# A change to a kernel

A Trainium2 kernel in raw Bass. Each change is traced through the code before it is run; then its result is given, and at the end why.

## The inputs

From the reference program:

~~~python
D_MODEL = 2048
BATCH = 1
SEQ = 256
DEPTH = 1
CTX_LEN = 256
GRID_W = 64
ATTN_HEADS = 8
ATTN_HEAD_DIM = 64
ATTN_VALUE_DIM = 2 * ATTN_HEAD_DIM
ATTN_WIDTH = ATTN_HEADS * ATTN_VALUE_DIM
QK_WIDTH = 2 * ATTN_HEADS * ATTN_HEAD_DIM
ROPE_THETA = 10000.0
Q_BLOCK = 128
POOL_WINDOWS = (2, 4, 8, 16)
POOL_GROUPS = len(POOL_WINDOWS)
POOL_WIDTH = D_MODEL // 2
POOL_GROUP_DIM = POOL_WIDTH // POOL_GROUPS
N_BRANCHES = 2
D_FF = 4 * D_MODEL
EPS = 1e-6
Q_OFF = 0
K_OFF = Q_OFF + QK_WIDTH
V_OFF = K_OFF + QK_WIDTH
P_OFF = V_OFF + ATTN_WIDTH
G_OFF = P_OFF + POOL_WIDTH
IN_WIDTH = G_OFF + N_BRANCHES * D_MODEL
DEPTH_2 = 2
N_MIXERS = 3
HEAD_DIM = 64
ROPE_DIM = HEAD_DIM // 4
ROPE_THETA_2 = 500000.0
NORM_EPS = 1e-5
A_HEADS = D_MODEL // HEAD_DIM
A_KV_HEADS = A_HEADS // 8
A_GROUP = A_HEADS // A_KV_HEADS
A_WIDTH = A_HEADS * HEAD_DIM
A_KV_WIDTH = A_KV_HEADS * HEAD_DIM
A_IN = 2 * A_WIDTH + 2 * A_KV_WIDTH
A_WINDOW = 128
A_QBLOCK = 128
B_HEADS = D_MODEL // HEAD_DIM
def setup_inputs(seed=0):
    out = dict(first_inputs(seed))
    for name, value in second_inputs(seed + 1).items():
        if name != "x":
            out[name + "_2"] = value
    return out
def setup_inputs(seed=0):
    import zlib
    import numpy as np
    out = dict(_drawn_inputs(seed))
    spreads = {}
    factors = {'q_norm_w': 4.414,
     'k_norm_w': 3.638,
     'lambda_q1': 8.0,
     'lambda_q2': 3.935,
     'norm_w_2': 8.0,
     'final_norm_w_2': 2.784,
     'a_sinks_2': 8.0,
     'b_cmp_k_pos_2': 8.0,
     'b_cmp_k_w1_2': 3.632,
     'b_cmp_k_w2_2': 3.637,
     'b_cmp_v_pos_2': 6.603}
    for name, (base, spread) in spreads.items():
        noise = np.random.default_rng([zlib.crc32(name.encode()), seed]).standard_normal(out[name].shape)
        drawn = base * np.exp(spread * noise) if base else spread * noise
        out[name] = __import__('jax').numpy.asarray(drawn.astype(out[name].dtype))
    for name, factor in factors.items():
        out[name] = (out[name] * factor).astype(out[name].dtype)
    return out
~~~

## The kernel

This version passes the check below. Parts that the changes do not touch are left out, as marked.

~~~python
from contextlib import ExitStack
import concourse.bass as bass
import concourse.mybir as mybir
import numpy as np
F32, F32R, I32 = mybir.dt.float32, mybir.dt.float32r, mybir.dt.int32
ACT = mybir.ActivationFunctionType
ALU = mybir.AluOpType
AX = mybir.AxisListType
P = 128
D = 2048
KT = D // P
NW = 512
UK = 4
L = 256
T = L // P
HEADS1, VD = 8, 128
# ... lines 17 to 26 left out
PHASES = [("front", 32, 48), ("att", 32, 8), ("up", 16, 8), ("wo", 16, 4),
          ("mlp", 128, 48), ("a_in", 20, 5), ("a_z", 16, 4), ("a_out", 16, 4), ("b_att", 29, 8), ("b_z", 16, 4),
          ("b_out", 16, 4)]
UNIT, GROUP = {}, {}
UNITS = _g = 0
for _name, _nu, _ng in PHASES:
    UNIT[_name], GROUP[_name] = UNITS, _g
    UNITS, _g = UNITS + _nu, _g + _ng
FRONT = [("u", 0), ("u", 1), ("k", 0), ("k", 1), ("q", 0), ("q", 1), ("v", 0), ("v", 1)]
FRONT_COLS = {"q": 0, "k": W1, "v": 2 * W1, "u": 3 * W1}
# ... lines 37 to 55 stand in the diff
for _e in range(4):
    for _i in CONDITIONS_MLP:
        LOADED_BEHIND[UNIT["mlp"] + 16 * _e + _i] += ["sum"]
LOADS = CONDITIONS_FIRST * ["mod"]
for _u in range(UNITS):
    LOADS += ["plain"] + LOADED_BEHIND[_u]
LOAD_OF_UNIT = [n for n, kind in enumerate(LOADS) if kind == "plain"]
LOAD_OF_COND = [n for n, kind in enumerate(LOADS) if kind == "mod"]
LOAD_OF_SUM = [n for n, kind in enumerate(LOADS) if kind == "sum"]
# ... lines 65 to 81 left out
V_NORM1, V_NORM2, V_NORM_A, V_NORM_B, V_POOL, V_SUBLN, V_KPOS, V_VPOS, V_END = 0, 16, 32, 48, 64, 72, 73, 89, 105
STEPS = {0: ("turn", "b_kc"), 2: ("hidden", 0), 4: ("turn_hidden", 0), 5: ("out", 0), 6: ("turn", "b_vc"),
         7: ("turn", "b_q0"), 8: ("hidden", 1), 9: ("turn", "b_q1"), 10: ("turn_hidden", 1), 11: ("out", 1),
         12: ("turn", "b_ks"), 13: ("norm", 1), 14: ("turn", "b_kw"), 15: ("turn", "b_q2")}
def plus(base, step, i):
    return base if i is None else base + step * i
def dit_kernel(nc, a, out):
    ctx = ExitStack()
    sb = lambda n, s, d=F32: ctx.enter_context(nc.sbuf_tensor(n, s, d))
    sem = lambda n: ctx.enter_context(nc.semaphore(n))
    v3 = lambda ap, n: ap.rearrange("p (t n) -> p t n", n=n)
    raw = sb("raw", [P, 4, UK, NW])
    whi = sb("whi", [P, 2, UK, NW], F32R)
    wlo = sb("wlo", [P, 2, UK, NW], F32R)
    xhi = sb("xhi", [P, KT, L], F32R)
    xlo = sb("xlo", [P, KT, L], F32R)
    with nc.sbuf_tensor("hhi", [P, 8, L], F32R) as hhi, nc.sbuf_tensor("hlo", [P, 8, L], F32R) as hlo:
        pass
    qkv = sb("qkv", [P, 10240])
    with nc.sbuf_tensor("front", [P, 8192], F32), nc.sbuf_tensor("ghi", [P, KT, L], F32R) as ghi, \
            nc.sbuf_tensor("glo", [P, KT, L], F32R) as glo:
# ... lines 103 to 106 left out
    arena = sb("arena", [P, 16384])
    res, rows, big = arena[:, 0:4096], arena[:, 4096:8192], arena[:, 8192:16384]
    res3, rows3 = v3(res, D), v3(rows, D)
    ident = sb("ident", [P, P])
    cols1 = sb("cols1", [P, P])
    cols2 = sb("cols2", [P, V_END])
    modcol = sb("modcol", [P, 64])
    scale_x, shift_x = sb("scale_x", [P, KT]), sb("shift_x", [P, KT])
    sel = sb("sel", [P, P + 2])
    tab = sb("tab", [P, 768])
    sinks = sb("sinks", [P, 32])
    silu_c = sb("silu_c", [P, 2, KT])
# ... lines 119 to 128 left out
    qkw = v3(big[:, 2560:2688], HD)
    qkws = v3(big[:, 2688:2816], HD)
    rcos, rsin = v3(big[:, 2816:3200], HD), v3(big[:, 3200:3584], HD)
# ... lines 132 to 138 stand in the diff
    u_rows = v3(big[:, 6144:8192], W1)
    front_out = {("q", 0): qk6[:, 0:2], ("k", 0): qk6[:, 2:4], ("k", 1): qk6[:, 4:6], ("v", 0): v1[:, 0:2], ("v", 1): v1[:, 2:4],
                 ("u", 0): u_rows}
    gates = v3(big, 2 * D)
    dT = v3(res[:, 2048:4096], L)
    cflat = sb("cflat", [P, 2 * KT + 30])
# ... lines 145 to 150 stand in the diff
    probT = rows[:, 1792:2304]
    slab2 = v3(rows[:, 3072:3840], P)
    slab = v3(rows[:, 1024:1792], P)
    slabT = rows[:, 2304:3072]
    orow, osq = v3(rows[:, 3840:4096], VD), sb("osq", [P, VD])[:, :]
    upa, upb = v3(res[:, 0:1024], NW), v3(res[:, 1024:2048], NW)
    yacc = v3(big[:, 0:4096], D)
    gated_out = v3(qkv[:, 0:1024], NW)
    cond_sum, ones = qkv[:, 4096:6144], sel[:, 0:P]
    mix_tile = lambda kt: 2 * (kt // 4) + kt % 2 + 8 * (kt % 4 // 2)
    ga_b, gm_b = qkv[:, 4096:6144], qkv[:, 6144:8192]
    gate_sum = (qkv[:, 8192:8704], qkv[:, 8832:9344])
# ... lines 163 to 167 left out
    norm, norm_q, norm_half = (silu_c[:, 0, 8 + T * n:8 + T * n + T] for n in range(3))
    sq_part = silu_c[:, 1, 8:16].rearrange("p (t n) -> p t n", t=T)
    mean_o, rstd_o = silu_c[:, 0, 14:15], silu_c[:, 0, 15:16]
    rope_t = [qkv[:, 9472 + 128 * n:9472 + 128 * (n + 1)] for n in range(4)]
    kv_a = v3(qkv[:, 0:1024], NW)
    items = lambda x, n: x.rearrange("p (c u n) -> p c u n", c=2, u=2)[:, :, :, 0:n]
    queries_of = lambda x: x.rearrange("p (g t j n) -> p g t j n", g=KVG, t=T, j=4)
    kT_a, qT_a = qkv[:, 1024:2048], qkv[:, 2048:6144]
    kv6 = v3(qkv[:, 0:3072], 1536)
    qT_b, kTs, kTw = qkv[:, 3072:7168], qkv[:, 7168:8192], qkv[:, 8192:9216]
    kc_pair = cols1[:, 0:KVG * 2 * NC].rearrange("p (g c n) -> p g c n", g=KVG, c=2)
# ... lines 179 to 182 left out
    ATTN["a"].update(
        qT=queries_of(qT_a), kT=(kT_a, kT_a), gate=qkv[:, 6144:7168], half=4 * [qkv[:, 7168:8192]], norm=qkv[:, 9216:9472],
        norm_w=qkv[:, 7168:7424].rearrange("p (t n) -> p t n", t=T),
        prob=[rows[:, 1040 * n:1040 * (n + 1)] for n in range(2)], probT=(rows[:, 2080:3104], qkv[:, 8192:9216]),
# ... lines 187 to 189 left out
    ATTN["b"].update(
        qT=queries_of(qT_b), kT=(kTs, kTw), gate=qkv[:, 9216:10240], half=half_b, norm=tab[:, 384:640],
# ... lines 192 to 199 left out
    w2c = qkv[:, 9216:9472].rearrange("p (w k n) -> p w k n", w=2, k=2)
    hx, hy, hz = (z2[0:60, 0, 256 * n:256 * (n + 1)] for n in range(3))
    hT, hT_wide = v3(z2[:, 0, 768:888], 60), v3(z2[:, 1, 0:960], 480)
    gT = qkv[:, 9984:10240]
# ... lines 204 to 206 left out
    fin_w, fin_junk = qkv[:, 3072:5120], v3(qkv[:, 5120:9216], D)
    acc = ctx.enter_context(nc.psum_tensor("acc", [P, 4, NW], F32))
    turn = ctx.enter_context(nc.psum_tensor("turn", [P, 2, NW], F32))
    aux = ctx.enter_context(nc.psum_tensor("aux", [P, 2, NW], F32))
# ... lines 211 to 218 left out
    act_chain, dve_chain = sem("act_chain"), sem("dve_chain")
# ... lines 220 to 226 left out
    cond_ready, lam_done, sin_arg, sin_done = sem("cond_ready"), sem("lam_done"), sem("sin_arg"), sem("sin_done")
# ... lines 228 to 233 left out
    cond_summed, norm_columns, norm_taken = sem("cond_summed"), sem("norm_columns"), sem("norm_taken")
    y_done, y_ready, head_turned, headT_ready, up_hi, up_ready = (sem(n) for n in (
        "y_done", "y_ready", "head_turned", "headT_ready", "up_hi", "up_ready"))
# ... lines 237 to 256 left out
        b, rows = FRONT_PRODUCTS[p // 12][p % 12]
# ... lines 258 to 261 left out
        b, rows = FRONT_PRODUCTS[quarter][n]
# ... lines 263 to 267 left out
    def chained(eng, signal):
        count = [0, 0]
        def link(ins, i=None):
            count[0] += 1
            ins.then_inc(signal, 1)
            eng.wait_ge(signal, plus(count[0], count[1], i))
        def looped(per, turns):
            count[1] = per
            start = count[0]
            def end():
                assert count[0] - start == per, (count[0] - start, per)
                count[0], count[1] = start + per * turns, 0
            return end
# ... lines 281 to 283 left out
    def _(sp):
        count = {"load": 0, "plain": 0, "mod": 0, "sum": 0}
        def load(kind, src, narrow=False):
# ... lines 287 to 289 left out
            if n >= 4:
# ... lines 291 to 295 left out
                else:
                    sp.wait_ge(cond_summed, before.count("sum"))
# ... lines 298 to 359 left out
        for t, half, through, n in ((0, 0, final_act, 1), (0, 1, final_act, 2), (1, 0, final_dve, 1), (1, 1, final_act, 3)):
# ... lines 361 to 365 left out
    def _(pool):
        pool.memset(neghalf[:, :], -0.5).then_inc(half_set, 1)
        first = [
# ... lines 369 to 426 left out
        at = ATTN["a"]
# ... lines 428 to 454 left out
    def _(act):
        for signal in (head_sq, exp1):
            act.sem_inc(signal, 1)
        link, looped = chained(act, act_chain)
        def split_halves(first, n, i=None, per=0, loads=0):
            loads = loads or per
            for k, half in ((h // 2, h % 2) for h in range(first, first + n)):
                if k < UNITS:
                    n = LOAD_OF_UNIT[k]
                    if half == 0:
                        act.wait_ge(raw_in[n % 4], plus(16 * (n // 4 + 1), 4 * loads, i))
                    if k >= 2:
                        act.wait_ge(units_used, plus(2 * k - 3 + half, 2 * per, i))
                    on = slice(half * UK // 2, (half + 1) * UK // 2)
                    act.activation(whi[:, k % 2, on], raw[:, n % 4, on], ACT.Copy).then_inc(hi_ready, 1)
        def split(u, n, i=None, per=0, loads=0):
            split_halves(2 * u, 2 * n, i, per, loads)
        def group_done(last, i=None, per=0):
            act.wait_ge(units_used, plus(2 * last + 2, 2 * per, i))
# ... lines 474 to 500 left out
        act.activation(cols1[:, 96:128], aux[:, 0, 0:32], ACT.Copy).then_inc(cols_ready, 1)
        act.wait_ge(cols_ready, 1)
        act.activation(silu_c[:, :, :].rearrange("p c k -> p (c k)"), cols1[:, 96:128], ACT.Silu).then_inc(silu_exp, 1)
# ... lines 504 to 510 left out
        def copy_front_condition(m):
            act.wait_ge(cond_used, 4 * m + 4)
            act.wait_ge(modcol_ready, 1 + m)
            act.activation(modrow1, aux[:, 0, :], ACT.Copy).then_inc(modrow_ready, 1)
        def front_build(n):
# ... lines 516 to 519 left out
            act.wait_ge(cond_ready, quarter + 1)
# ... lines 521 to 535 left out
        act.activation(cols1[:, 0:96], turn[:, 0, 0:96], ACT.Copy)
        act.activation(cols2[:, :], turn[:, 0, P:P + V_END], ACT.Copy).then_inc(cols_ready, 1)
# ... lines 538 to 580 left out
        u0, g0 = UNIT["att"], GROUP["att"]
        def copy_pool(g):
            act.wait_ge(y_done, g + 1)
            for d in range(2):
                ins = act.activation(dT[:, 2 * g + d, :], acc[:, 3, d * L:(d + 1) * L], ACT.Copy,
                                     scale=cols2[:, V_POOL + 2 * g + d:V_POOL + 2 * g + d + 1])
            ins.then_inc(y_ready, 1)
        def copy_head(h):
            act.wait_ge(head_turned, h + 1)
            act.activation(heads[:, h, :], aux[:, 1, 256:512], ACT.Copy, scale=cols2[:, V_SUBLN:V_SUBLN + 1]).then_inc(headT_ready, 1)
        def round_up(g):
            src = dT[:, 2 * g:2 * g + 2, :] if g < 4 else heads[:, 2 * g - 8:2 * g - 6, :]
            act.wait_ge(units_used, 2 * (UNIT["up"] - 4 + 2 * (g // 4) + 1) + 2)
            if g < 4:
                act.wait_ge(y_ready, g + 1)
# ... lines 596 to 598 left out
        for h in range(HEADS1):
# ... lines 600 to 607 left out
            def copy_probs(t):
                act.wait_ge(attn_turned, plus(t + 1, T, h))
                act.activation(probT, aux[:, 0, :], ACT.Copy).then_inc(attnT_ready, 1)
# ... lines 611 to 636 stand in the diff
        round_up(7)
        def build_mix(i):
            for g in (2 * i, 2 * i + 1):
                build(BUILD["mix"] + g, mix_tile(2 * g), ghi, lambda k: 0.5)
        u0 = UNIT["up"]
# ... lines 642 to 646 left out
        def squares(n, group, junk, tiles=range(T)):
            cols = slice(n * NW, (n + 1) * NW)
            for t in tiles:
                if len(tiles) == 1 and t == 0:
# ... lines 651 to 655 left out
        def build_rows(g, t, k, dst):
# ... lines 657 to 659 left out
            for n in range(4):
                on = slice(n * P, (n + 1) * P)
                ins = act.activation(mtmp[:, g % 2, on], turn[:, g % 2, on], ACT.Identity, scale=scale_x[:, k + n:k + n + 1],
                                     bias=shift_x[:, k + n:k + n + 1])
            link(ins)
            act.activation(dst[:, k:k + 4, t * P:(t + 1) * P], v3(mtmp[:, g % 2, :], P), ACT.Copy).then_inc(hi_rounded, 1)
        for n in range(4):
# ... lines 667 to 670 left out
            if n < 3:
                squares(n, GROUP["wo"] + n, rows3)
        u0 = 2 * UNIT["mlp"]
        squares(3, GROUP["wo"] + 3, rows3, (0,))
# ... lines 675 to 677 left out
        squares(3, GROUP["wo"] + 3, rows3, (1,))
# ... lines 679 to 682 left out
        for g in range(4, 8):
            build(BUILD["mlp"] + g, 2 * g, xhi, lambda k: scale_x[:, k:k + 1], lambda k: shift_x[:, k:k + 1])
            if g < 6:
                split_halves(u0 + g, 1)
        def quarter(e, u0, b0, loads=16):
            def relu(n):
                group_done(u0 + 4 * n + 3, e, 16)
# ... lines 690 to 727 left out
        def copy_norm(n, at):
            act.wait_ge(norm_turned, n + 1)
            act.activation(at["norm"], aux[:, 1, 0:L], ACT.Copy).then_inc(norm_copied, 1)
        u0 = UNIT["a_in"]
        for g in range(5):
# ... lines 733 to 746 left out
            if g == 0:
                act.wait_ge(norm_ready, 1)
                scaled(kv_a, banks(0), ACT.Copy, norm).then_inc(acc_freed, 1)
            else:
                scaled(q2[:, :, (g - 1) * NW:g * NW], banks(g), ACT.Copy, norm_q).then_inc(acc_freed, 1)
        def attention(name):
# ... lines 753 to 755 left out
            first = 2 * UNIT[at["z"]]
# ... lines 757 to 810 left out
        u0, g0 = UNIT["b_att"], GROUP["b_att"]
        for n in range(4):
# ... lines 813 to 823 left out
            if n < 3:
                scaled(kv6[:, :, n * NW:(n + 1) * NW], banks(g0 + n), ACT.Copy, norm).then_inc(acc_freed, 1)
            else:
                act.activation(gT, banks(g0 + 3)[:, 0, 0:L], ACT.Copy).then_inc(gT_ready, 1)
        def step(kind, n):
# ... lines 829 to 832 left out
            elif kind == "hidden":
                act.wait_ge(hid_ready, n + 1)
                act.activation(hx, aux[0:60, 0, 0:256], ACT.Copy).then_inc(gelu_x, 1)
                act.wait_ge(gelu_arg, n + 1)
                act.activation(hy, hy, ACT.Tanh, scale=0.7978845608028654).then_inc(gelu_tanh, 1)
            elif kind == "turn_hidden":
                act.wait_ge(hT_turned, n + 1)
                if n == 0:
                    act.activation(hT, v3(aux[:, 1, 0:120], 60), ACT.Copy).then_inc(hT_ready, 1)
# ... lines 842 to 847 left out
            elif kind == "out":
# ... lines 849 to 854 left out
                else:
                    act.activation(v_all, aux[0:HG * NC, 0, 0:256], ACT.Copy).then_inc(cmp_stored, 1)
        for u in range(16):
            split(u0 + 13 + u + 2, 1)
            if u == 0:
                act.wait_ge(gates_turned, 1)
                scaled(gate_b, v3(banks(g0 + 3)[:, 1, 0:L], P)[:, :, 0:B_GATES], ACT.Sigmoid, norm).then_inc(acc_freed, 1)
# ... lines 862 to 879 left out
    def _(dve):
        dve.sem_inc(modcol_taken, 1)
        link, looped = chained(dve, dve_chain)
        bc = lambda ap, shape: ap.to_broadcast(shape)
        def split_halves(first, n, i=None, per=0):
            for k, half in ((h // 2, h % 2) for h in range(first, first + n)):
                if k < UNITS:
                    on = slice(half * UK // 2, (half + 1) * UK // 2)
                    dve.wait_ge(hi_ready, plus(2 * k + 1 + half, 2 * per, i))
                    dve.tensor_tensor(wlo[:, k % 2, on], raw[:, LOAD_OF_UNIT[k] % 4, on], whi[:, k % 2, on].bitcast(F32), ALU.subtract)\
                       .then_inc(lo_ready, 1)
        def split(u, n, i=None, per=0):
            split_halves(2 * u, 2 * n, i, per)
        def group_done(last, i=None, per=0):
            dve.wait_ge(units_used, plus(2 * last + 2, 2 * per, i))
# ... lines 895 to 909 left out
        def left_operand_of_conditions():
            sc = silu_c[:, :, :].rearrange("p c k -> p k c")
            dve.memset(cflat[:, 2 * KT:], 0.0).then_inc(modw_ready, 1)
            dve.tensor_copy(cvec, sc).then_inc(modw_ready, 1)
        def mean_of_blocks(t, sums, eps):
            dve.wait_ge(sumsq_ready, sums)
            link(dve.tensor_reduce(mean[:, t:t + 1], sq_part[:, t:t + 1], AX.X, ALU.add))
            dve.tensor_scalar(mean[:, t:t + 1], mean[:, t:t + 1], 1.0 / D, eps, ALU.mult, ALU.add).then_inc(mean_ready, 1)
        dve.wait_ge(silu_exp, 1)
        left_operand_of_conditions()
        def first_mean(t0):
            dve.wait_ge(sumsq_ready, t0 + T)
            dve.tensor_scalar(mean[:, t0:t0 + T], lam[:, 4 + t0:4 + t0 + T], 1.0 / D, EPS1, ALU.mult, ALU.add).then_inc(mean_ready, 1)
# ... lines 923 to 929 left out
        mc = modcol[:, :].rearrange("p (s c) -> p c s", c=2)
        def take_front_condition(m):
# ... lines 932 to 934 left out
            dve.tensor_copy(modcol[:, at:at + 8], aux[:, 1, 0:8]).then_inc(modcol_taken, 1)
            if shift:
# ... lines 937 to 944 left out
                ins.then_inc(cond_ready, 1)
# ... lines 946 to 951 left out
        def add_product(p):
# ... lines 953 to 955 left out
            dve.tensor_tensor(dst, banks(p), dst, ALU.add).then_inc(acc_freed, 1)
        def tables():
            dve.wait_ge(params_in, 16 * SMALL)
            for n in range(2):
                ins = dve.tensor_tensor_reduce(out=big[:, 3680:3744], in0=lamv[:, 2 * n, :], in1=lamv[:, 2 * n + 1, :], scale=1.0,
                                               scalar=0.0, op0=ALU.mult, op1=ALU.add, accum_out=lam[:, n:n + 1])
# ... lines 962 to 975 left out
            link(dve.tensor_scalar(angk, angk, 12582912.0, None, ALU.add))
            link(dve.tensor_scalar(angk, angk, -12582912.0, None, ALU.add))
            for part in (6.28125, 0.0019350051879882812, 3.0199159819567e-07):
                link(dve.scalar_tensor_tensor(ang, angk, -part, ang, ALU.mult, ALU.add))
# ... lines 980 to 982 left out
            dve.tensor_scalar(angk, angk, -1.0, float(np.float32(np.pi / 2)), ALU.mult, ALU.add).then_inc(sin_arg, 1)
        halves = lambda x: x.rearrange("p s (c f two d) -> p s c f two d", c=2, f=2, two=2)
        pairs_of = lambda x: x.rearrange("p s (c d) -> p s c d", c=2)
        def mean_squares(h, i):
            src = qk6[:, :, bass.ds(h * P, P)]
            link(dve.tensor_tensor(slab, src, src, ALU.mult), i)
            link(dve.tensor_reduce(mean[:, 0:12], slab.rearrange("p s (c d) -> p (s c) d", c=2), AX.X, ALU.add), i)
            dve.tensor_scalar(mean[:, 0:12], mean[:, 0:12], 1.0 / HD, EPS1, ALU.mult, ALU.add).then_inc(mean_ready, 1)
# ... lines 991 to 999 left out
                                            sw[:, :, :, two, :], ALU.mult)
            link(ins, i)
# ... lines 1002 to 1008 stand in the diff
            for kk in tiles:
                kt = UK * k + kk
                x = cflat[:, 2 * kt:2 * kt + 1]
# ... lines 1012 to 1018 stand in the diff
                ins.then_inc(cond_summed, 1)
                dve.wait_ge(cond_summed, plus(c + 1, 4, i))
        norm_summed = 0
        def sum_for_norm(count):
            for c in range(norm_summed, norm_summed + count):
                if c >= 8 and c % 4 == 0:
                    dve.wait_ge(norm_columns, c // 4 - 1)
                sum_rows(norm_sums[c // 4], SUM["norm"] + c, c % 4, range(UK))
# ... lines 1027 to 1033 left out
        for quarter in range(4):
            for b in range(8):
                products = [12 * quarter + p for p, (c, _) in enumerate(FRONT_PRODUCTS[quarter]) if c == b]
                sums = FRONT_SUMS[quarter][b]
# ... lines 1038 to 1047 left out
                if quarter < 3 and b == 6:
                    take_front_condition(2 * (quarter + 1) + 1)
                if (quarter, b) == (3, 7):
# ... lines 1051 to 1058 stand in the diff
                    add_product(products[-1])
                if quarter and b == 1:
                    for n in range(2):
# ... lines 1062 to 1067 left out
                if quarter == 1 and b == 1:
                    dve.wait_ge(lam_done, 1)
                    link(dve.tensor_tensor(lam[:, 4:5], lam[:, 2:3], lam[:, 3:4], ALU.subtract))
                    link(dve.tensor_scalar(lam[:, 5:6], lam[:, 4:5], LAM_INIT, None, ALU.add))
                if quarter == 3 and b == 5:
                    dve.wait_ge(acc_freed, 12 * quarter + 8)
                    mean_squares(0, None)
        u0 = UNIT["att"]
        def low_up(g):
# ... lines 1077 to 1083 stand in the diff
                dve.tensor_scalar(lam[:, 0:2], lam[:, 0:2], -(HD ** -0.5), None, ALU.mult).then_inc(max1, 1)
            def probabilities(t):
                dve.wait_ge(exp1, 1 + (plus(t + 1, T, h)))
                link(dve.reciprocal(s8[:, 0, 0:2], lam[:, 2:4]), i)
                link(dve.tensor_scalar(prob[:, 1, :], prob[:, 1, :], s8[:, 0, 1:2], lam[:, 5:6], ALU.mult, ALU.mult), i)
                dve.scalar_tensor_tensor(prob[:, 0, :], prob[:, 0, :], s8[:, 0, 0:1], prob[:, 1, :], ALU.mult, ALU.subtract)\
                   .then_inc(attn1, 1)
            def output(t):
                root = RMS["att1"] + (2 if last else 3) + t
                dve.wait_ge(head_sq, 1 + (plus(t + 1, T, h)))
                link(dve.tensor_tensor_reduce(out=osq, in0=orow[:, t, :], in1=orow[:, t, :], scale=1.0, scalar=0.0, op0=ALU.mult,
                                              op1=ALU.add, accum_out=mean_o), i)
                dve.tensor_scalar(mean_o, mean_o, 1.0 / VD, EPS1, ALU.mult, ALU.add).then_inc(mean_ready, 1)
                dve.wait_ge(rstd_ready, plus(root, 3, h))
                ins = dve.tensor_scalar(orow[:, t, :], orow[:, t, :], rstd_o, 1.0 - LAM_INIT, ALU.mult, ALU.mult)
                if t == 0:
# ... lines 1100 to 1142 stand in the diff
                dve.wait_ge(bias_in, 16 * (b // 4 + 1))
            dve.wait_ge(modcol_ready, 1 + CONDITIONS1 + b + 1)
            part = (ga_b, gm_b)[b // 4][:, (b % 4) * NW:(b % 4 + 1) * NW]
            dve.tensor_tensor(part, aux[:, 1 if b < 4 else b % 2, :], part, ALU.add).then_inc(modcol_taken, 1)
# ... lines 1147 to 1149 left out
        def split_and_sum(u, c):
            for half in range(2):
                sum_rows(gate_sum[c // 4 % 2], SUM["gates"] + c, c % 4, (2 * half, 2 * half + 1))
                split_halves(2 * u + half, 1)
        for i in range(4):
# ... lines 1155 to 1157 left out
            def gated_sum(n, dst):
                for t in range(T):
                    ins = dve.scalar_tensor_tensor(dst[:, t, :], gates[:, t, ga[n]], 1.0, acc[:, 2 * n + t, :], ALU.add, ALU.mult)
                return ins
            split_and_sum(u0 + 2, 2 * i)
            split(u0 + 3, 1)
            gated_sum(0, upa).then_inc(acc_freed, 1)
# ... lines 1165 to 1170 stand in the diff
            split(u0 + 5, 1)
        SUMMED_WITH = {3: 8, 4: 9, 6: 10, 7: 11, 8: 12, 10: 13, 11: 14, 12: 15}
        for n in range(4):
# ... lines 1174 to 1192 left out
            if n < 3:
                group_done(u0 + 3)
                link(dve.tensor_tensor(gated_out, banks(n), bc(ga_b[:, cols].unsqueeze(1), [P, T, NW]), ALU.mult))
                dve.wait_ge(x_in[n], 16)
                dve.tensor_tensor(res3[:, :, cols], res3[:, :, cols], gated_out, ALU.add).then_inc(acc_freed, 1)
                split_halves(2 * (u0 + 5) + 1, 1)
        def add_rows(t):
# ... lines 1200 to 1202 left out
            return dve.tensor_tensor(res3[:, t, cols], res3[:, t, cols], gated_out[:, t, :], ALU.add)
# ... lines 1204 to 1220 left out
        group_done(UNIT["wo"] + 15)
# ... lines 1222 to 1239 left out
        def quarter(e, u0, g0, b0, s0, last=False, conditions=False):
# ... lines 1241 to 1269 left out
            for n in range(4):
# ... lines 1271 to 1283 left out
                dve.tensor_tensor(part, banks(n), part, ALU.add).then_inc(acc_freed, 1)
                if last:
# ... lines 1286 to 1288 left out
                    dve.tensor_tensor(res3[:, :, cols], res3[:, :, cols], part, ALU.add).then_inc(res_done, 1)
            if not last:
                split(u0 + 18, 1, e, 16)
        def norms(n, root):
            dve.wait_ge(sumsq_ready, 4 + 4 * T + T * n)
            dve.tensor_scalar(mean[:, 0:T], lam[:, 6:8], 1.0 / D, EPS2, ALU.mult, ALU.add).then_inc(mean_ready, 1)
# ... lines 1295 to 1298 left out
        with dve.Fori(0, 4) as e:
            end = looped(12, 4)
# ... lines 1301 to 1343 left out
        def attention(name):
# ... lines 1345 to 1347 left out
            first = 2 * UNIT[at["z"]]
            gate3 = v3(at["gate"], L)
            def half_gate(g):
                group_done(UNIT[at["z"]] + 4 * g + 3)
                dve.wait_ge(norm_copied, z0 // KVG + 1)
                dve.tensor_tensor(v3(at["half"][g], L), acc[:, 2:4, :].rearrange("p b (c n) -> p (b c) n", c=2),
                                  bc(at["norm"].unsqueeze(1), [P, 4, L]), ALU.mult).then_inc(acc_freed, 1)
# ... lines 1355 to 1373 left out
            def weigh(q):
# ... lines 1375 to 1377 left out
                total = s8[:, q % 2, 0:4]
# ... lines 1379 to 1385 left out
                dve.tensor_tensor(x, x, bc(total.unsqueeze(2), [P, 4, keys]), ALU.mult).then_inc(weighed, 1)
# ... lines 1387 to 1392 left out
            def outputs(n):
# ... lines 1394 to 1399 left out
                dve.tensor_tensor(v3(at["o"][n], P), v3(aux[:, n % 2, :], P), gate3[:, :, t * P:(t + 1) * P], ALU.mult)                   .then_inc(taken, 1)
            def outputs_low(n):
                g, t = divmod(n, T)
                tiles, tok = slice(4 * g, 4 * g + 4), slice(t * P, (t + 1) * P)
                dve.wait_ge(o_hi, r0 + n + 1)
                dve.tensor_tensor(glo[:, tiles, tok], v3(at["o"][n], P), ghi[:, tiles, tok].bitcast(F32), ALU.subtract)                   .then_inc(gated, 1)
            heads_cmp = lambda x: x.rearrange("p (h n) -> p h n", h=HG)
            def compressed_maxima(n):
# ... lines 1408 to 1410 left out
                if n >= 1:
                    dve.tensor_copy(cmp_pT, aux[0:HG * NC, n % 2, P:2 * P]).then_inc(cmp_pT_ready, 1)
# ... lines 1413 to 1427 left out
            for q in range(ns + 4):
# ... lines 1429 to 1442 left out
                elif name == "b" and q == ns:
                    dve.wait_ge(cmp_scored, ROUNDS + 1)
                    dve.tensor_copy(cmp_pT, aux[0:HG * NC, 0, P:2 * P]).then_inc(cmp_pT_ready, 1)
# ... lines 1446 to 1459 left out
        def add_output(name, n, tiles=slice(0, T)):
# ... lines 1461 to 1475 left out
        dve.memset(cols1[:, 0:KVG * 2 * NC], 0.0).then_inc(zeroed, 1)
# ... lines 1477 to 1547 left out
    def _(pe):
        for signal, n in ((modcol_ready, 1), (slab_turned, 1)):
            pe.sem_inc(signal, n)
        def multiply(u, k, k_units, bank0, k_first=0, hi=xhi, lo=xlo, i=None, per=0, tiles=range(UK), used=True, tile=lambda kt: kt,
                     rows=range(T), rounded=None):
            for half in range(2):
                pair = [kk for kk in tiles if kk // 2 == half]
# ... lines 1555 to 1558 left out
                if rounded is not None:
                    pe.wait_ge(hi_rounded, rounded)
                for x, w in ((hi, whi), (lo, whi), (hi, wlo)):
                    if w is wlo and pair[0] % 2 == 0:
                        pe.wait_ge(lo_ready, plus(2 * u + 1 + half, 2 * per, i))
                    if x is lo and rounded is not None:
                        pe.wait_ge(xt_ready, rounded)
                        rounded = None
                    for kk in pair:
                        kt = k_first + UK * k + kk
                        for t in rows:
                            mm = pe.matmul(acc[:, bank0 + t, :], x[:, tile(kt), t * P:(t + 1) * P], w[:, u % 2, kk],
                                           start=kt == k_first and x is hi and w is whi,
                                           stop=kt == k_first + UK * k_units - 1 and w is wlo, skip_group_check=True)
# ... lines 1573 to 1575 left out
        def last_units(u, bank0, hi, lo, tile=lambda kt: kt, between=None):
            for t in range(T):
                for k, tiles in ((2, (0, 1, 2, 3)), (3, (0, 1)), (3, (2, 3))):
                    if between is not None and (t, k, tiles[0]) == (T - 1, 3, 2):
                        between()
                    mm = multiply(u + k - 2, k, 4, bank0, 0, hi, lo, tiles=tiles, tile=tile, rows=(t,), used=t == T - 1)
                if t == 0:
                    mm.then_inc(first_rows_done, 1)
        def product(u0, g, k_units, k_first=0, hi=xhi, lo=xlo, built=None, i=None, per=0, g_count=0, g_per=0):
            if g_count >= 2:
                pe.wait_ge(acc_freed, plus(g_count - 1, g_per, i))
            for k in range(k_units):
                multiply(u0 + k, k, k_units, 2 * (g % 2), k_first, hi, lo, i, per, rounded=None if built is None else built(k))
        def condition(c, k, bank):
            n = LOAD_OF_COND[c]
            pe.wait_ge(raw_in[n % 4], 16 * (n // 4 + 1))
            for kk in range(UK):
                kt = UK * k + kk
                mm = pe.matmul(bank[32 * kk:32 * (kk + 1), :], cflat[:, 2 * kt:2 * kt + 32], raw[:, n % 4, kk],
                               start=k == 0, stop=k == 3, tile_position=(0, 32 * kk))
            mm.then_inc(cond_used, 1)
        def front_condition(c):
            if c % 4 == 0:
                pe.wait_ge(modrow_ready, c // 4)
            condition(c, c % 4, aux[:, 0, :])
        def front_columns(m):
            pe.wait_ge(modrow_ready, m + 1)
            pe.wait_ge(modcol_taken, 1 + m)
            for s in range(4):
                mm = pe.matmul(aux[:, 1, 2 * s:2 * s + 2], modrow1[:, s * P:(s + 1) * P], sel[:, P:P + 2], start=True, stop=True)
            mm.then_inc(modcol_ready, 1)
        def norm_column(g, columns):
# ... lines 1608 to 1615 stand in the diff
            if n >= 2:
                pe.wait_ge(xt_ready, n - 1)
# ... lines 1618 to 1622 left out
        def turn_rows(name, src, pairs=range(8), i=None, per=0, ready=None):
            for g in pairs:
                n = (BUILD[name] if name in BUILD else name) + g
                if ready is not None:
# ... lines 1627 to 1636 left out
        def first_group(name, build, src, hi=xhi, lo=xlo, ready=None):
# ... lines 1638 to 1640 left out
            for k in range(4):
                pe.wait_ge(xt_ready, built(build)(k))
                for kk in range(UK):
                    multiply(UNIT[name] + k, k, 4, 2 * (g % 2), 0, hi, lo, tiles=(kk,))
                    if k == 0:
                        turn_rows(build, src, (4 + kk,), ready=ready)
        def turned_groups(name, count, build, src):
            first_group(name, build, src)
            product(UNIT[name] + 4, GROUP[name] + 1, 4, built=built(build), g_count=GROUP[name] + 1)
            groups(name, count // 2 - 1, first=2, build=build)
        def groups(name, turns, first=0, build=None):
            with pe.Fori(0, turns) as i:
                for n in range(2):
                    product(UNIT[name] + 4 * (first + n), GROUP[name] + first + n, 4, built=built(build), i=i, per=8,
                            g_count=GROUP[name] + first + n, g_per=2)
        pe.wait_ge(c_in, 48)
        pe.transpose(aux[:, 0, 0:32], c_rows, ident[0:32, 0:32]).then_inc(setup_turned, 1)
# ... lines 1658 to 1673 left out
        for p, (quarter, (b, rows)) in enumerate((q, x) for q in range(4) for x in FRONT_PRODUCTS[q]):
# ... lines 1675 to 1721 left out
        u0, g0 = UNIT["att"], GROUP["att"]
# ... lines 1723 to 1740 left out
        for h in range(HEADS1):
# ... lines 1742 to 1751 left out
            def turn_probs(t):
                pe.wait_ge(attn1, plus(t + 1, T, h))
                for k in range(4):
                    mm = pe.transpose(aux[:, 0, k * P:(k + 1) * P], prob[:, 0, k * P:(k + 1) * P], ident[:, :])
# ... lines 1756 to 1766 left out
            if h == 0:
                pe.wait_ge(norm_taken, 1)
# ... lines 1769 to 1787 left out
        u0, g0 = UNIT["up"], GROUP["up"]
        def sum_rows(b):
            pe.wait_ge(cond_summed, SUM["gates"] + (4 * b + 4 if b < 4 else 32))
            pe.wait_ge(modcol_taken, 1 + CONDITIONS1 + (b if b < 4 else b - 1))
            total, bank = (gate_sum[b % 2], 1) if b < 4 else (cond_sum[:, (b - 4) * NW:(b - 3) * NW], b % 2)
            pe.matmul(aux[:, bank, :], ones, total, start=True, stop=True).then_inc(modcol_ready, 1)
# ... lines 1794 to 1796 left out
        for i in range(4):
            for k in range(4):
                if k % 2 == 0:
                    pe.wait_ge(acc_freed, g0 + 2 * i + k // 2 - 1)
                if i == 0:
                    pe.wait_ge(up_ready, 2 * k + 2)
# ... lines 1803 to 1808 stand in the diff
                    sum_rows(0)
        u0, g0 = UNIT["wo"], GROUP["wo"]
        for n in range(4):
            pe.wait_ge(acc_freed, g0 + n - 1)
            for k in range(4 if n < 3 else 2):
# ... lines 1814 to 1818 left out
                if k == 3 and n == 0 or k == 1 and n > 1:
                    sum_rows(max(n, 1))
# ... lines 1821 to 1827 left out
        u0, g0 = UNIT["mlp"], GROUP["mlp"]
        def first_columns():
            def part(t, k, tiles, rounded=None):
                multiply(u0 + k, k, 4, 2 * (g0 % 2), tiles=tiles, rows=(t,), used=t == 1, rounded=rounded)
# ... lines 1832 to 1845 left out
            for k in (2, 3):
                for n in range(2):
                    multiply(u0 + k, k, 4, 2 * (g0 % 2), tiles=(2 * n, 2 * n + 1), rounded=built("mlp")(k) if n == 0 else None)
                    if (k, n) == (2, 0):
                        turn_pair(7)
        def quarter(e, u0, g0, b0, s0, first=False, last=False):
# ... lines 1852 to 1854 left out
            if first:
# ... lines 1856 to 1859 left out
            for k in range(4):
                multiply(u0 + 4 + k, k, 4, 2, i=e, per=16)
                if last and k in (0, 3):
                    for b in (4, 5) if k == 0 else (6, 7):
                        sum_rows(b)
# ... lines 1865 to 1899 left out
        u0, g0 = UNIT["a_in"], GROUP["a_in"]
# ... lines 1901 to 1911 left out
        def multiply_gate(u, k, tiles):
            for kk in tiles:
                if kk % 2 == 0:
                    pe.wait_ge(hi_ready, 2 * u + 1 + kk // 2)
                kt = UK * k + kk
                w_hi, w_lo = whi[:, u % 2, kk], wlo[:, u % 2, kk]
                for w, x in ((w_hi, xhi), (w_hi, xlo), (w_lo, xhi)):
                    if w is w_lo and kk % 2 == 0:
                        pe.wait_ge(lo_ready, 2 * u + 1 + kk // 2)
# ... lines 1921 to 1926 left out
        def multiply_out(name, i, tiles=range(UK)):
            n, k = OUT_ORDER[i]
            multiply(UNIT[name] + i, k, 4, 2 * ((GROUP[name] + n) % 2), 0, ghi, glo, tiles=tiles)
        def attention(name):
# ... lines 1931 to 1933 left out
            def fill(half):
                u, part = divmod(half, 2)
                tiles = (0, 1) if part == 0 else (2, 3)
# ... lines 1937 to 2051 left out
        through = lambda g: pe.wait_ge(acc_freed, GROUP["a_out"] + g // 2 + 1)
# ... lines 2053 to 2056 left out
        u0, g1 = UNIT["b_att"], GROUP["b_att"]
# ... lines 2058 to 2128 left out
def shape_constants():
    f = np.float32
    sel = np.zeros((P, P + 2), f)
# ... lines 2132 to 2148 left out
        for tiles in (slice(0, 2), slice(2, 4)):
# ... lines 2150 to 2192 left out
~~~

## The check

Each version is built for the chip and then run in the instruction-level simulator with its race detector on. The run must end, and the outputs must be finite and agree with the reference within bounds. A version can fail by a data race, a semaphore race, a deadlock, NaN or inf, wrong values, a read of memory that it has not written, or a refusal by the build. The simulator fills memory that was never written with NaN and refuses most reads of bytes that still belong to an earlier tile.

## Change 1, to the kernel above

~~~diff
--- before.py
+++ after.py
@@ -37,19 +37,22 @@
 EARLY_CONDITIONS = {2: 1, 3: 3}
 FRONT_CONDITIONS = ((0, 4, 1, 1, 1, 1, 1, 1), (1, 1, 1, 1, 1, 1, 1, 1), (1, 1, 1, 1, 1, 1, 0, 0))
 COLUMNS_AT = 2
-FRONT_SUMS = ((0, 0, 2, 0, 0, 0, 2, 2), (0, 0, 2, 2, 0, 0, 2, 2), (0, 0, 2, 2, 0, 0, 2, 2), (1, 1, 2, 2, 1, 1, 2, 0))
+FRONT_SUMS = ((0, 0, 0, 0, 0, 0, 0, 0), (0, 0, 2, 2, 0, 0, 2, 2), (0, 0, 2, 2, 0, 0, 2, 2), (1, 1, 2, 2, 1, 1, 0, 0))
 BY_BLOCK = [(b, rows) for b, (name, _) in enumerate(FRONT) for rows in range(2 if name in "kv" else 1)]
 FRONT_PRODUCTS = [[(0, 0), (1, 0), (2, 0), (3, 0), (2, 1), (3, 1)] + BY_BLOCK[6:]] + 3 * [BY_BLOCK]
 CONDITIONS1 = 8
 CONDITIONS_FIRST = 8
 CONDITIONS_AT = [n for quarter in FRONT_CONDITIONS for n in quarter]
 SUM = {"norm": 0, "gates": 32, "mlp": 48}
-SUM_COLUMNS = {(0, 7): 0, (1, 3): 1, (1, 7): 2, (2, 3): 3, (2, 7): 4, (3, 2): 5, (3, 4): 6, (3, 7): 7}
+SUM_COLUMNS = {(1, 6): 0, (2, 1): 1, (2, 6): 2, (3, 1): 3, (3, 4): 4, (3, 7): 5}
+FRONT_SUMMED = 24
 CONDITIONS_UP, CONDITIONS_WO, CONDITIONS_MLP = (1, 3, 5, 7, 9, 11, 13, 15), (2, 3, 5, 6, 7, 9, 10, 11), (4, 6, 11, 13)
 LOADED_BEHIND = {u: [] for u in range(UNITS)}
 for _u in range(32):
     LOADED_BEHIND[_u + 2] += (CONDITIONS_AT[_u] if _u < 24 else 0) * ["mod"]
     LOADED_BEHIND[_u + 2] += (FRONT_SUMS[(_u + 1) // 8][(_u + 1) % 8] if _u < 31 else 0) * ["sum"]
+for _h in range(8):
+    LOADED_BEHIND[UNIT["att"] + 4 * _h + 2].append("sum")
 for _name, _at in (("up", CONDITIONS_UP), ("wo", CONDITIONS_WO)):
     for _i in _at:
         LOADED_BEHIND[UNIT[_name] + _i] += ["sum"]
@@ -132,7 +135,7 @@
     posf, ang, angk, invf = (v3(big[:, 3584 + 16 * n:3600 + 16 * n], ROT) for n in range(4))
     scale_ctx, shift_ctx = big[:, 3648:3664], big[:, 3664:3680]
     junk = big[:, 4096:6144]
-    norm_sums = [res[:, 0:NW], rows[:, 0:NW]] + 3 * [res[:, 0:NW], res[:, NW:2 * NW]]
+    norm_sums = [res[:, 0:NW], rows[:, 0:NW]] + 2 * [res[:, 0:NW], res[:, NW:2 * NW]]
     c_rows = big[0:32, 3744:3872]
     qk6 = v3(qkv[:, 0:6144], W1)
     v1 = v3(qkv[:, 6144:10240], W1)
@@ -145,6 +148,8 @@
     cvec = cflat[:, 0:2 * KT].rearrange("p (k c) -> p k c", c=2)
     band = rows[:, 2048:4096].rearrange("p (s g n) -> p s g n", s=2, g=4)
     poolw = big[:, 6144:8192].rearrange("p (g c n) -> p g c n", g=4, c=2)
+    norm_sums += [qkv[:, 1024:1536], qkv[:, 0:512]]
+    norm_part = res[:, 1024:1536]
     cosw, sinw = v3(tab[:, 0:384], HD), v3(tab[:, 384:768], HD)
     heads = v3(res[:, 0:2048], L)
     prob = v3(rows[:, 0:1024], NW)
@@ -611,26 +616,27 @@
             def copy_output(t):
                 act.wait_ge(head_out, plus(t + 1, T, h))
                 act.activation(orow[:, t, :], acc[:, 2, 0:VD], ACT.Copy).then_inc(head_sq, 1)
-            split(u0 + 2, 1, h, 4)
+            u = u0 + 4 * h
+            split(u + 2, 1)
             exponentials(0)
             if h < 4:
                 copy_pool(h)
-            split(u0 + 3, 1, h, 4)
+            split(u + 3, 1)
             copy_probs(0)
             if h:
                 copy_head(h - 1)
             exponentials(1)
-            split(u0 + 4, 1, h, 4)
+            split(u + 4, 1)
             copy_output(0)
             copy_probs(1)
             if h == HEADS1 - 1:
                 for g in range(4):
                     round_up(g)
-            split_halves(2 * (u0 + 5), 1, h, 4)
-            group_done(u0 + 3, h, 4)
+            split_halves(2 * u + 10, 1)
+            group_done(u + 3)
             act.activation(gates[:, :, h * NW:(h + 1) * NW], banks(0), ACT.Tanh, scale=0.5).then_inc(acc_freed, 1)
             copy_output(1)
-            split_halves(2 * (u0 + 5) + 1, 1, h, 4)
+            split_halves(2 * u + 11, 1)
         for g in range(4, 7):
             round_up(g)
         copy_head(7)
@@ -1002,7 +1008,7 @@
         def finish_slab(i):
             link(dve.tensor_tensor(pairs_of(slab), pairs_of(slab), bc(cosw.unsqueeze(2), [P, 6, 2, HD]), ALU.mult), i)
             dve.tensor_tensor(slab, slab, slab2, ALU.add).then_inc(slab_ready, 1)
-        def sum_rows(total, c, k, tiles, i=None):
+        def sum_rows(total, c, k, tiles, i=None, first=None):
             n = LOAD_OF_SUM[c]
             if tiles[0] == 0:
                 dve.wait_ge(raw_in[n % 4], plus(16 * (n // 4 + 1), 80, i))
@@ -1012,7 +1018,7 @@
                 if kt == 0:
                     ins = dve.tensor_scalar(total, raw[:, n % 4, kk], x, None, ALU.mult)
                 else:
-                    ins = dve.scalar_tensor_tensor(total, raw[:, n % 4, kk], x, total, ALU.mult, ALU.add)
+                    ins = dve.scalar_tensor_tensor(total, raw[:, n % 4, kk], x, total if first is None or kk else first, ALU.mult, ALU.add)
                 if kk < UK - 1:
                     link(ins, i)
             if tiles[-1] == UK - 1:
@@ -1051,8 +1057,8 @@
                     dve.wait_ge(pooled, 4)
                     rotate(0, None, RMS["att1"] + 1)
                     finish_slab(None)
-                    dve.wait_ge(norm_columns, 8)
-                    dve.tensor_copy(modcol[:, :], aux[:, 1, 448:512]).then_inc(norm_taken, 1)
+                    dve.wait_ge(norm_columns, 6)
+                    dve.tensor_copy(modcol[:, 0:48], aux[:, 1, 448:496]).then_inc(norm_taken, 1)
                 norm_summed = sum_for_norm(max(sums - 1, 0))
                 split(8 * quarter + b + 2, 1)
                 if quarter:
@@ -1077,7 +1083,10 @@
             dve.wait_ge(up_hi, g + 1)
             src = dT[:, 2 * g:2 * g + 2, :] if g < 4 else heads[:, 2 * g - 8:2 * g - 6, :]
             dve.tensor_tensor(xlo[:, 2 * g:2 * g + 2, :], src, xhi[:, 2 * g:2 * g + 2, :].bitcast(F32), ALU.subtract).then_inc(up_ready, 1)
-        def head(h, i, squares=True, last=False):
+        def total_of(c):
+            return norm_part if c < FRONT_SUMMED + 3 else norm_sums[c // 4]
+        def head(h, squares=True, last=False):
+            i = None
             def maximum(t):
                 dve.wait_ge(scores1, plus(t + 1, T, h))
                 link(dve.tensor_reduce(lam[:, 0:2], turn[:, :, :], AX.X, ALU.max), i)
@@ -1100,43 +1109,38 @@
                     link(ins, i)
                 else:
                     ins.then_inc(head_done, 1)
-            split_halves(2 * (u0 + 2), 1, h, 4)
+            u, c = 2 * (u0 + 4 * h), FRONT_SUMMED + h
+            split_halves(u + 4, 1)
             maximum(0)
-            split_halves(2 * (u0 + 2) + 1, 1, h, 4)
+            split_halves(u + 5, 1)
             probabilities(0)
-            split_halves(2 * (u0 + 3), 1, h, 4)
+            sum_rows(total_of(c), SUM["norm"] + c, c % 4, (0, 1), None, norm_part)
+            split_halves(u + 6, 1)
             if not last:
                 rotate(h + 1, i, plus(RMS["att1"] + 2, 3, h))
             maximum(1)
-            split_halves(2 * (u0 + 3) + 1, 1, h, 4)
+            split_halves(u + 7, 1)
             probabilities(1)
             if not last:
                 finish_slab(i)
-            split(u0 + 4, 1, h, 4)
+            split_halves(u + 8, 2)
             output(0)
             if last:
                 for g in range(4):
                     low_up(g)
-            split_halves(2 * (u0 + 5), 1, h, 4)
+            split_halves(u + 10, 1)
+            sum_rows(total_of(c), SUM["norm"] + c, c % 4, (2, 3))
             output(1)
             if squares:
                 dve.wait_ge(slab_turned, 1 + plus(2, 1, h))
                 mean_squares(h + 2, i)
-            split_halves(2 * (u0 + 5) + 1, 1, h, 4)
+            split_halves(u + 11, 1)
         dve.wait_ge(slab_turned, 2)
         mean_squares(1, None)
-        with dve.Fori(0, HEADS1 - 2) as h:
-            end = looped(14, HEADS1 - 2)
-            head(h, h)
-            end()
-        head(HEADS1 - 2, None, squares=False)
-        head(HEADS1 - 1, None, squares=False, last=True)
+        for h in range(HEADS1):
+            head(h, squares=h < HEADS1 - 2, last=h == HEADS1 - 1)
         for g in range(4, 7):
             low_up(g)
-        dve.wait_ge(norm_taken, 1)
-        link(dve.tensor_tensor(scale_x[:, :], mc[:, 0, 16:32], cols1[:, 64:80], ALU.add))
-        link(dve.scalar_tensor_tensor(scale_x[:, :], scale_x[:, :], 1.0, cols2[:, V_NORM2:V_NORM2 + KT], ALU.add, ALU.mult))
-        dve.tensor_tensor(shift_x[:, :], mc[:, 0, 0:16], cols1[:, 48:64], ALU.add).then_inc(cond_ready, 1)
         low_up(7)
         def add_condition(b):
             if b % 4 == 0:
@@ -1165,6 +1169,13 @@
             if i > 0:
                 build_mix(i - 1)
             split_and_sum(u0 + 4, 2 * i + 1)
+            if i == 0:
+                dve.wait_ge(norm_columns, 8)
+                dve.tensor_copy(modcol[:, 48:64], aux[:, 0, 0:16]).then_inc(norm_taken, 1)
+                dve.wait_ge(norm_taken, 2)
+                link(dve.tensor_tensor(scale_x[:, :], mc[:, 0, 16:32], cols1[:, 64:80], ALU.add))
+                link(dve.scalar_tensor_tensor(scale_x[:, :], scale_x[:, :], 1.0, cols2[:, V_NORM2:V_NORM2 + KT], ALU.add, ALU.mult))
+                dve.tensor_tensor(shift_x[:, :], mc[:, 0, 0:16], cols1[:, 48:64], ALU.add).then_inc(cond_ready, 1)
             group_done(u0 + 3)
             link(gated_sum(1, upb))
             dve.tensor_tensor(rows3[:, :, cols], upa, upb, ALU.add).then_inc(acc_freed, 1)
@@ -1608,8 +1619,8 @@
             pe.wait_ge(cond_summed, 4 * g + 4)
             pe.wait_ge(modcol_taken, 1 + columns)
             for s in range(4):
-                at = 448 + 8 * g + 2 * s
-                mm = pe.matmul(aux[:, 1, at:at + 2], norm_sums[g][:, s * P:(s + 1) * P], sel[:, 0:2], start=True, stop=True)
+                at = 448 + 8 * g + 2 * s if 4 * g < FRONT_SUMMED else NW + 8 * g + 2 * s - 2 * FRONT_SUMMED
+                mm = pe.matmul(aux[:, at < NW, at % NW:at % NW + 2], norm_sums[g][:, s * P:(s + 1) * P], sel[:, 0:2], start=True, stop=True)
             mm.then_inc(norm_columns, 1)
         def front_rows(n):
             quarter, src, pair = n // 4, (res3, rows3)[n // 2 % 2], n % 2
@@ -1803,6 +1814,9 @@
                 multiply(u0 + 4 * i + k, k % 2, 2, 2 * (k // 2), 8 * (k // 2))
                 if i > 0 and k == 1:
                     turn_mix(i - 1)
+                if i == 0 and k == 1:
+                    for g in (6, 7):
+                        norm_column(g, 0)
                 if i == 0 and k == 0:
                     turn_head(HEADS1 - 1)
                 if (i, k) == (3, 0):
~~~

### Trace

1. The hunks in order.
- Tables: quarter 0 of `FRONT_SUMS` becomes zero and quarter 3 drops to 8. `SUM_COLUMNS` gets six entries. `FRONT_SUMMED = 24`, and one "sum" load is placed behind unit `att + 4h + 2` for each of eight heads.
- Buffers: `norm_sums` has six front totals, then `qkv[:, 1024:1536]` and `qkv[:, 0:512]`. `norm_part = res[:, 1024:1536]` is new.
- ACT heads: unit numbers are plain integers `u = u0 + 4 * h`.
- `sum_rows` gains `first`, the source at `kk == 0`.
- DVE front end: `norm_columns` 6, and a copy of 48 columns of `modcol`.
- DVE heads: the loop is unrolled and each head sums rows in two halves. The scale_x/shift_x block is removed here.
- DVE up phase: at `i == 0` it copies 16 columns from aux bank 0, then builds scale_x and shift_x.
- PE: `norm_column` picks bank 1 or bank 0, and columns 6 and 7 are issued at i=0, k=1.

2. Counts. The front sums are 0 + 8 + 8 + (1+1+2+2+1+1) = 24, and eight heads make 32, the base of `SUM["gates"]`. Group 0 (c 0..3) ends at (1,3) and its column is at (1,6). Group 1 ends at (1,7), column (2,1). Group 2 ends at (2,3), column (2,6). Group 3 ends at (2,7), column (3,1). Group 4 ends at (3,2), column (3,4). Group 5 ends at (3,5), column (3,7). No column is asked for before its sums.

3. Reuse of the front totals. `dve.wait_ge(norm_columns, c // 4 - 1)` gives c=8 a wait for 1 (column 0 read `res[0:512]`), c=12 a wait for 2, c=16 for 3 and c=20 for 4. Group 4 overwrites the total of group 2, whose column is the third. Group 5 overwrites that of group 3, whose column is the fourth. These waits cover the overwrites.

4. Raw slots in a head. Let unit u+2 be load n. Then the sum is n+1, u+3 is n+2, u+4 is n+3, u+5 is n+4 and the next head's u+6 is n+5, which reuses the sum's slot. DVE finishes the sum's second half before `split_halves(u + 11, 1)` in the same head, and u+6 is split only in the next head. No cyclic need appears in the DVE order. The SP loads of this phase are left out.

5. Are `qkv[1024:1536]` and `qkv[0:512]` free? `qk6` has rows of 1024, and its first two rows hold q. These two pieces are q columns 0..511 of t=1 and t=0, which are heads 0..3. The first is written at h=3 (c=27), after `rotate(3, ...)` ran in h=2. `rotate(4)` and `mean_squares(5)` use columns from 512 up. The second is written at h=4. Both the reader and the writer are DVE, and between the reads and the writes DVE waits on `dve_chain` through `link`, so this is closed.

6. The running sum by head, with `total_of(c)` as destination and `norm_part` always passed as `first` in the first half.
- h=0, c=24: kt = 0, so `tensor_scalar` writes norm_part, and kk 1..3 add onto it.
- h=1, c=25, and h=2, c=26: kk=0 reads norm_part and writes norm_part. Correct.
- h=3, c=27: kk=0 reads norm_part and writes `qkv[1024:1536]`; the rest adds there. Correct.
- h=4, c=28: k=0, kt=0, so `tensor_scalar` writes `qkv[0:512]`. `first` is unused.
- h=5, c=29: total is `qkv[0:512]`, k=1, kk=0, kt=4. The line reads `total if first is None or kk else first`. `first` is norm_part and kk is 0, so the source is `res[:, 1024:1536]`. The c=28 partial is overwritten and lost.
- h=6 and h=7 do the same, losing c=29 and c=30.
Group 7 therefore ends as norm_part plus c=31 only.

7. What do those bytes hold at h=5? `heads = v3(res[:, 0:2048], L)` with L = 256 puts head 4 at res 1024:1280 and head 5 at 1280:1536. ACT runs `copy_head(h - 1)` inside head h, so `copy_head(4)` at h=5 writes 1024:1280 and `copy_head(5)` at h=6 writes 1280:1536.

8. Is the DVE read at h=5 ordered before that ACT write? DVE: `probabilities(0)` increments attn1, then kk=0 of c=29 reads norm_part. ACT: `split(u + 3, 1)`, `copy_probs(0)` (waits attn_turned), `copy_head(4)` (waits head_turned 5). PE turns the probabilities on attn1, which DVE raises before its read. head_turned 5 follows the output of head 4, finished in the previous iteration. ACT's split of u+3 waits on units_used for u+1, whose low halves precede this head's sum. So none of the printed waits covers the read. PE's place for `turn_head(4)` is left out. It would order the pair only if PE first waited on something DVE signals after the read, such as the low half of unit u+3. ACT places the copy before `exponentials(1)` and before its split of u+4, which suggests an early turn.

9. The same pair recurs at h=6 for `res[1280:1536]`. With the intended use only through h=3, norm_part is last read two heads before `copy_head(4)`; the extra reads at h=5 and later create the conflict.

10. The added columns. g=6: at = 512 + 2s, so bank 0 columns 2s; g=7 gives 8 + 2s. DVE copies `aux[:, 0, 0:16]` after `norm_columns` 8. The destinations `modcol[48:64]` and `[0:48]` join to 64 columns. PE reads norm_sums[6] and [7] after `cond_summed` 28 and 32. SBUF sources are legal for TensorE, and PSUM to SBUF is legal for VectorE. The moved scale_x block has `norm_taken` 2, so its copy has landed.

11. Does the lost sum reach an output? The group 7 column becomes part of the scale and shift for the second norm, through `scale_x[:, :]` and `mc[:, 0, 16:32]`. The result would be wrong in 512 condition columns, finite but off.

12. Weighing. The wrong `first` at c=29, 30 and 31 is certain from the printed lines. It also makes DVE read head bytes that ACT writes with no printed wait between them, at h=5 and h=6. The race detector would meet that pair during attention, long before any comparison. If the unseen PE order happened to order them, wrong values would remain. The forecast is a data race on `res[:, 1024:1536]`.

Verdict before the run: it fails with a data race (chance of passing: 3 in 100).

### Result

The version failed with a data race.

~~~text
RaceCondition: Single-core race (core 0)
WRITE(arena) without proper synchronization with prior op READ(arena) which is DVE instruction #505, but this WRITE is only synchronized with DVE instructions through #504.
Prior Instruction I-4888 : DVE TensorScalarPtr wait:S[raw_in0]>=480 out=[dt.float32@qkv_set:[[10240, 128], [1, 512]]] in=[dt.float32@raw_set:[[8192, 128], [1, 512]], dt.float32@cflat_set+8:[[62, 128], [1, 1]], dt.float32@arena_set+1024:[[16384, 128], [1, 512]]] op0=AluOpType.mult reverse0=False op1=AluOpType.add reverse1=False apply_transpose=False is_tensor_scalar_addr=False is_scalar_tensor_tensor=True is_tensor_tensor_scan=False negate_second_output=False  update:S[dve_chain]++1
Current Instruction I-1670 : ACT Activation wait:S[head_turned]>=5 out=[dt.float32@arena_set+1024:[[16384, 128], [1, 256]]] in=[dt.float32@aux_set+768:[[1024, 128], [1, 256]], 0, dt.float32@cols2_set+72:[[105, 128], [1, 1]], 0] func=ActivationFunctionType.Copy  update:S[headT_ready]++1
~~~

## Trying a fix

Steps 6 to 8 found it. DVE #505 is c=29: `cflat_set+8` is kt 4, source `arena_set+1024` is `norm_part`, destination is `qkv[:, 0:512]`. ACT's `head_turned>=5` write is `copy_head(4)`. Only c through 27 may take `norm_part` as `first`; later sums need their own total.

~~~diff
--- before.py
+++ after.py
@@ -1115,5 +1115,5 @@
             split_halves(u + 5, 1)
             probabilities(0)
-            sum_rows(total_of(c), SUM["norm"] + c, c % 4, (0, 1), None, norm_part)
+            sum_rows(total_of(c), SUM["norm"] + c, c % 4, (0, 1), None, norm_part if c < FRONT_SUMMED + 4 else None)
             split_halves(u + 6, 1)
             if not last:
~~~

From c=28 on no instruction touches `norm_part`, so its last read is at h=3, two heads before `copy_head(4)`, and c=29 to 31 add onto `qkv[:, 0:512]`. This mends both the race and the lost partial sums. No count or load changes. What remains is the later path that the race hid: columns 6 and 7 in aux bank 0 and the moved scale block, where left-out waits could matter. Chance of passing: 85 in 100.

The patched version passed the check.

The pass bears out that the stray read was the racing one. It was not shown on a chip, and no run tested the lost sums alone. The patch cures the fault, adds no wait and gives up nothing of the change. The forecast's "no instruction touches `norm_part`" is false: `copy_head(4)` and `copy_head(5)` write those bytes; what ends at h=3 is the sums' use.

## Why change 1 failed

The rule comes from the message: a write to bytes that another engine reads must be ordered after that read, and being ordered after the engine's preceding instruction is not enough. Before the change all the norm sums ended in the front phase, and the DVE heads read nothing of `res[:, 1024:1536]`, so `copy_head(4)` and `copy_head(5)` needed no wait for a sum. The change has c=29 to 31 take `norm_part` as `first`, and no wait orders `copy_head(4)` after the read of c=29.

A chip would be harmed. The engines run in parallel unless a semaphore orders them, and even a fortunate order loses the sums of 28, 29 and 30.

The trace in hindsight. The forecast was right, and steps 6 to 8 decided it.

Step 11 is false where it says "The group 7 column becomes part of the scale and shift". Group 7 fills `modcol[56:64]`, that is s = 28 to 31, inside `mc[:, 0, 16:32]`, so it enters the scale only; the shift takes `mc[:, 0, 0:16]`.

Step 8 left PE's place for `turn_head(4)` open because those lines are left out, and step 12 rested on that. The result settles it: no wait covered the read. The second fault, the lost sums, is absent from the patched version; its wrong values were not run separately.

To carry over. When a running sum moves to a new buffer partway through an unrolled loop, check the source and destination of each trip, and pass the old buffer as source only up to the handover trip. Then check who next writes the old buffer and which wait follows its last read.
